# A change to a kernel

A Trainium2 kernel in raw Bass. Each change is traced through the code before it is run; then its result is given, and at the end why.

## The inputs

From the reference program:

~~~python
D_MODEL = 2048
BATCH = 1
SEQ = 256
DEPTH = 1
CHUNK = 64
EPS = 1e-6
M_HEADS = 4
M_DV = 256
M_DQK = 128
M_WIDTH = M_HEADS * M_DV
M_QK_WIDTH = M_HEADS * M_DQK
C_WIDTH = 1024
C_GROUPS = 8
C_KERNEL = 3
D_FF = 5504
F_KERNEL = 3
SPLIT_SIZES = (M_QK_WIDTH, M_QK_WIDTH, M_WIDTH, M_WIDTH, M_HEADS, M_HEADS,
               C_WIDTH, C_WIDTH, C_WIDTH, D_MODEL, D_MODEL)
IN_WIDTH = sum(SPLIT_SIZES)
F_GATE_OFFSET = 2 * M_QK_WIDTH + 2 * M_WIDTH + M_HEADS
DEPTH_2 = 2
N_MIXERS = 2
NORM_EPS = 1e-6
GLA_HEADS = 4
GLA_QK = D_MODEL // 2
GLA_V = D_MODEL
GLA_DK = GLA_QK // GLA_HEADS
GLA_DV = GLA_V // GLA_HEADS
GLA_GATE_RANK = 16
GLA_GATE_TAU = 16.0
GLA_CHUNK = 64
GLA_IN = 2 * GLA_QK + 2 * GLA_V + GLA_GATE_RANK
MLA_HEADS = 16
MLA_Q_RANK = 512
MLA_KV_RANK = 512
MLA_NOPE = 128
MLA_ROPE = 64
MLA_V = 128
MLA_WIDTH = MLA_HEADS * MLA_V
MLA_IN = MLA_Q_RANK + MLA_KV_RANK + MLA_ROPE + MLA_WIDTH
ROPE_THETA = 10000.0
Q_BLOCK = 128
_drawn_inputs = setup_inputs
def setup_inputs(seed=0):
    out = dict(first_inputs(seed))
    for name, value in second_inputs(seed + 1).items():
        if name != "x":
            out[name + "_2"] = value
    return out
def setup_inputs(seed=0):
    import zlib
    import numpy as np
    out = dict(_drawn_inputs(seed))
    spreads = {}
    factors = {'mlstm_head_g': 4.639, 'norm_ffn_g': 2.7, 'ffn_conv_b': 2.699}
    for name, (base, spread) in spreads.items():
        noise = np.random.default_rng([zlib.crc32(name.encode()), seed]).standard_normal(out[name].shape)
        drawn = base * np.exp(spread * noise) if base else spread * noise
        out[name] = __import__('jax').numpy.asarray(drawn.astype(out[name].dtype))
    for name, factor in factors.items():
        out[name] = (out[name] * factor).astype(out[name].dtype)
    return out
~~~

## The kernel

This version passes the check below. Parts that the changes do not touch are left out, as marked.

~~~python
from contextlib import ExitStack
import concourse.bass as bass
from concourse import mybir
P = 128
T = 256
D = 2048
KT = D // P
CHUNK = 64
PI = 3.14159265358979
PI_INSIDE = 3.1415925
EPS = 1e-6
M_HEADS, M_DV, M_DQK = 4, 256, 128
# ... lines 13 to 15 left out
G_HEADS, G_DK, G_DV, G_RANK, G_TAU = 4, 256, 512, 16, 16.0
A_HEADS, A_RANK, A_NOPE, A_ROPE, A_V = 16, 512, 128, 64, 128
A_TILES = A_RANK // P
HALF = A_ROPE // 2
UNIT = 1024
RING = 4
FREE = 1
LINE = 256
PHASES = [
    ("gates", 1, 2, 0, 0, 0),
    ("mix", M_HEADS, 24, 5, 5, 1),
    ("merge", KT // 2, 12, 4, 4, 0),
    ("wout", KT // 2, 4, 1, 1, 0),
    ("wup", F_TILES, 4, 1, 1, 0),
    ("wdown", KT // 2, 12, 1, 1, 0),
    ("rank", 1, 2, 0, 1, 0),
# ... lines 32 to 38 stand in the diff
N_CHUNKS = sum(n * units for _, n, units, *_ in PHASES) // 2
PARAMS = [
    ("g_mix", KT), ("g_ffn", KT), ("g_out", KT), ("g_pre0", KT), ("g_post0", KT), ("g_pre1", KT),
    ("g_post1", KT), ("b_gate", 1), ("b_mix", M_HEADS * 10), ("b_merge", 2 * KT), ("g_head", 8),
    ("w_conv", 3 * C_TILES), ("w_ffn", 8 * F_TILES), ("g_gla", G_DV // P), ("g_latent", 8),
    ("inv_freq", 1),
]
N_PARAMS = sum(n for _, n in PARAMS)
def program(nc, x_in, stream_in, params_in, v_bias_in, gk2_in, positions_in, out):
# ... lines 48 to 59 left out
    def unit_of(name, i, j):
        start, per = base[name]
        k = start[0] + j
        if i is None:
            return k, k % RING, k // RING
        assert per[0] % RING == 0
        return i * per[0] + k, k % RING, i * (per[0] // RING) + k // RING
    ctx = ExitStack()
    with ctx:
        def sb(name, shape, dt=fp32):
            return ctx.enter_context(nc.sbuf_tensor(name, shape, dt))
        def sem(name):
            return ctx.enter_context(nc.semaphore(name))
# ... lines 73 to 77 left out
        raw = sb("raw", [P, RING, UNIT])
        w_hi = sb("w_hi", [P, RING, UNIT], fp32r)
        w_lo = sb("w_lo", [P, RING, UNIT], fp32r)
        apart = sb("apart", [P, LINE // 4 * 3 // 4])
        n_hi = sb("n_hi", [P, KT, T], fp32r)
        n_lo = sb("n_lo", [P, KT, T], fp32r)
        par = sb("par", [P, N_PARAMS])
        normed_at = -(-nc.sbuf_base // 32) * 32
        normed = sb("normed", [P, 4, T])
# ... lines 87 to 91 left out
        rstd = sb("rstd", [P, T])
        g_both = sb("g_both", [P, KT])
        ones = sb("ones", [P, P])
# ... lines 95 to 101 left out
        eps_eps_col = sb("eps_eps_col", [P, 1])
# ... lines 103 to 107 left out
            def place(self, name, shape, dt=fp32):
                n = 4
                for s in shape[1:]:
                    n *= s
                t = nc.alloc_sbuf_tensor_at(name, shape, dt, offset=self.at)
                self.at += -(-n // 32) * 32
                assert self.at <= arena_end, (name, self.at - arena_end)
                return t
# ... lines 116 to 167 left out
        squares_all = Arena(arena_start).place("squares_all", [P, KT, T])
# ... lines 169 to 225 left out
        y2_at = a.at
        y2 = a.place("y2", [P, KT, T])
        c_hi = a.place("c_hi", [P, 2 * A_TILES, T], fp32r)
        c_lo = a.place("c_lo", [P, 2 * A_TILES, T], fp32r)
        kr_m = a.place("kr_m", [P, 2, T])
        causal = a.place("causal", [P, 3 * P])
        rope_t = a.place("rope_t", [P, 4, T])
# ... lines 233 to 235 left out
        kr = Arena(a.at).place("kr", [P, 2, T])
        a_gate = a.place("a_gate", [P, 4, T])
        a_out = a.place("a_out", [P, 4, T])
        row_max = a.place("row_max", [P, 2, 2])
        neg_max = a.place("neg_max", [P, 2, 2])
        row_sum = a.place("row_sum", [P, 2, 2])
        row_inv = a.place("row_inv", [P, 2, 2])
# ... lines 243 to 253 stand in the diff
        va = a.place("va", [P, 2, 4 * A_V])
        logits = a.place("logits", [P, 2, 3 * P])
        probs = a.place("probs", [P, 2, 3 * P])
        a = Arena(square_at)
        pos_i = a.place("pos_i", [P, T], i32)
        ang = a.place("ang", [P, T])
        turns_i = Arena(square_at).place("turns_i", [P, T], i32)
# ... lines 261 to 267 left out
        def pcols(name):
            at = 0
            for n, k in PARAMS:
                if n == name:
                    return par[:, at:at + k]
                at += k
# ... lines 274 to 285 left out
        acc = [pb("acc0"), pb("acc1")]
        tok = [pb("tok0"), pb("tok1")]
        att = [pb(f"att{i}") for i in range(4)]
# ... lines 289 to 313 left out
        raw_ready = [sem("raw_ready0"), sem("raw_ready1")]
        hi_ready = sem("hi_ready")
        lo_ready = sem("lo_ready")
        unit_done = sem("unit_done")
        acc_taken = [used_sem("acc_taken0"), used_sem("acc_taken1")]
# ... lines 319 to 322 left out
        stat_ready = sem("stat_ready")
        std_ready = sem("std_ready")
# ... lines 325 to 393 left out
        oghi_ready = sem("oghi_ready")
        oglo_ready = used_sem("oglo_ready")
        oglo_ready_dve = used_sem("oglo_ready_dve")
        y_scaled = sem("y_scaled")
        x_new = sem("x_new")
        total_step_done = sem("total_step_done")
# ... lines 400 to 406 stand in the diff
        lstat_ready = sem("lstat_ready")
        lstd_ready = sem("lstd_ready")
        cnormed_ready = sem("cnormed_ready")
        chi_ready = sem("chi_ready")
        c_ready = sem("c_ready")
        krm_zero = sem("krm_zero")
# ... lines 413 to 428 left out
        def taken(eng, b, name, i, j):
            eng.wait_ge(acc_taken[b], FREE + count(1 + b, name, i, j + 1))
# ... lines 431 to 434 left out
        class Chain:
# ... lines 436 to 447 left out
            def step(self, ins):
                ins.then_inc(self.steps, 1)
                self.n += 1
            def wait(self):
                self.eng.wait_ge(self.steps, self.n if self.i is None else self.i * self.per + self.n)
            def link(self, ins):
                self.step(ins)
                self.wait()
        NORM = {n: k for k, n in enumerate(["mix", "ffn", "pre0", "out", "post0", "pre1", "post1"])}
        STAT = {n: k for k, n in enumerate(["mix", "ffn", "out", "post0", "pre1", "post1"])}
        STAT["pre0"] = STAT["out"]
        POOLED = {n: k for k, n in enumerate(["ffn", "out", "post0", "post1"])}
        UNSCALED = {n: k for k, n in enumerate(["mix", "ffn", "pre0", "pre1"])}
# ... lines 461 to 466 stand in the diff
            def load_x(g):
                sp.dma_start(x[:, 4 * g:4 * g + 4, :], x_in[:, 4 * g:4 * g + 4, :]).then_inc(x_loaded[g], 16)
            load_x(0)
            sp.dma_start(raw[:, 0, :], stream_in[0, :, 0:UNIT]).then_inc(first_loaded, 16)
            load_x(1)
            sp.dma_start(raw[:, 1, :], stream_in[1, :, 0:UNIT]).then_inc(raw_ready[0], 16)
            load_x(2)
            load_x(3)
            sp.dma_start(raw[:, 2:4, :], stream_in[0:2, :, UNIT:2 * UNIT].rearrange("u p n -> p u n"))\
                .then_inc(raw_ready[1], 16)
            sp.wait_ge(lo_ready, 2)
            sp.dma_start(raw[:, 0:2, :], stream_in[2].rearrange("p (u n) -> p u n", u=2)).then_inc(raw_ready[0], 16)
# ... lines 479 to 481 left out
            sp.wait_ge(lo_ready, 4)
            sp.dma_start(raw[:, 2:4, :], stream_in[3].rearrange("p (u n) -> p u n", u=2)).then_inc(raw_ready[1], 16)
            def load(n, slot, source):
                sp.wait_ge(lo_ready, 2 * n - 2)
                sp.dma_start(raw[:, 2 * slot:2 * slot + 2, :],
                             stream_in[source].rearrange("p (u n) -> p u n", u=2)).then_inc(raw_ready[slot], 16)
# ... lines 488 to 493 left out
            for half in range(2):
                for c in range(2):
                    sp.wait_ge(lo_ready, 2 * (latent_at + 2 * half + c) - 2)
                    sp.dma_start(raw[:, 2 * c:2 * c + 2, :],
                                 stream_in[latent_at + 2 * c:latent_at + 2 * c + 2, :, half * UNIT:(half + 1) * UNIT]
                                 .rearrange("u p n -> p u n")).then_inc(raw_ready[c], 16)
# ... lines 500 to 514 left out
        def _(pe):
            def unit(name, i, j):
                u, s, _ = unit_of(name, i, j)
                pe.wait_ge(lo_ready, u + 1)
                return s
            def bank(b, name, i, j):
                uses = count(1 + b, name, i, j)
                if i is not None or uses:
                    pe.wait_ge(acc_taken[b], FREE + uses)
                return acc[b]
            def tile(out, s, c, hi, lo, k, first, last):
                wc = slice(c * P, (c + 1) * P)
                nc.tensor.matmul(out, w_hi[:, s, wc], hi[:, k, :], start=first, stop=False)
                nc.tensor.matmul(out, w_hi[:, s, wc], lo[:, k, :], start=False, stop=False)
                return nc.tensor.matmul(out, w_lo[:, s, wc], hi[:, k, :], start=False, stop=last)
            def feature_tile(name, i, j, b, use, hi, lo, wait_act=None, ready=(), unscaled=None, between=None,
                             within=None):
                o = bank(b, name, i, use)[:, 0:T]
                for n in range(2):
                    s = unit(name, i, j + n)
                    for c in range(8):
                        if wait_act is not None and c % 4 == 0:
                            four = wait_act * KT // 4 + 2 * n + c // 4 + 1
                            pe.wait_ge(act_ready, 3 * four)
                            pe.wait_ge(act_ready_dve, four)
                        if unscaled is not None:
                            pe.wait_ge(xlo_ready, UNSCALED[unscaled] * KT + 8 * n + c + 1)
                        if c % 4 == 0:
                            for signal, per in ready:
                                pe.wait_ge(signal, FREE + (8 * n + c + 4) // per)
                        if 8 * n + c == 12 and within is not None:
                            within()
                        last = tile(o, s, c, hi, lo, 8 * n + c, n + c == 0, 8 * n + c == KT - 1)
                    last.then_inc(unit_done, 1)
                    if n == 0 and between is not None:
                        between()
            def token_tiles(name, i, j, units, per_unit, width, hi, lo, k0=0, between=None):
# ... lines 552 to 555 left out
                for n in range(units):
# ... lines 557 to 569 left out
                    last.then_inc(unit_done, 1)
# ... lines 571 to 671 left out
            with pe.Fori(0, KT // 2) as i:
                for m in range(2):
                    feature_tile("merge", i, 6 * m, 1, 2 * m, n_hi, n_lo)
                    feature_tile("merge", i, 6 * m + 2, 0, 2 * m, n_hi, n_lo)
                    for n, (hi, lo) in enumerate(((hm_hi, hm_lo), (yc_hi, yc_lo))):
# ... lines 677 to 684 left out
                        last.then_inc(unit_done, 1)
# ... lines 686 to 696 left out
            with pe.Fori(0, KT // 2) as i:
                for m in range(2):
                    o = bank(1 - m, "wdown", i, 0)[:, 0:T]
                    for n in range(6):
# ... lines 701 to 704 left out
                        last.then_inc(unit_done, 1)
# ... lines 706 to 712 left out
            def scale_column():
                pe.wait_ge(rstd_ready, NORM["pre0"] + 1)
# ... lines 715 to 719 left out
            def gate_logits():
                taken(pe, 1, "rank", None, 0)
                pe.wait_ge(gk2_loaded, 16)
                pe.wait_ge(std_ready, NORM["out"] + 1)
# ... lines 724 to 729 left out
            def gla(i):
                first = isinstance(i, int)
# ... lines 732 to 742 left out
                for kc in range(4):
                    part = slice(CHUNK * (kc % 2), CHUNK * (kc % 2 + 1))
# ... lines 745 to 761 left out
                feature_tile("gla", i, 16, 0, 2, n_hi, n_lo)
                pe.wait_ge(at_ready, 5 * i + 5)
                pe.wait_ge(tok_taken, FREE + 2 * count(3, "gla", i, 1))
                for v in range(4):
                    o = att[1 + v // 2][:, (v % 2) * T:(v % 2 + 1) * T]
                    vv = slice(v * P, (v + 1) * P)
# ... lines 768 to 770 left out
                feature_tile("gla", i, 18, 1, 2, n_hi, n_lo)
                feature_tile("gla", i, 20, 0, 3, n_hi, n_lo)
                pe.wait_ge(osumlo_ready, FREE + i + 1)
                split_sum(osum_hi, osum_lo).then_inc(ostat_ready, 1)
                feature_tile("gla", i, 22, 1, 3, n_hi, n_lo)
            gla(0)
            with pe.Fori(1, G_HEADS) as i:
                gla(i)
            with pe.Fori(0, KT // 2) as i:
                for m in range(2):
                    feature_tile("glaout", i, 2 * m, m, 0, og_hi, og_lo,
# ... lines 782 to 799 stand in the diff
            bank(1, "latent", None, 0)
            pe.wait_ge(tok_taken, FREE + 2 * count(3, "latent", None, 0))
            for half in range(2):
                for step in range(10):
                    for t, late in ((0, 0), (1, 0), (2, 2)):
                        if 0 <= step - late < 8:
                            early_block(t, half, step - late)
                for c in range(8):
                    early_block(3, half, c)
            def late_tile(t, between):
                for half in range(2):
                    s = unit("latent", None, 2 * t + half)
                    for c in range(8):
# ... lines 813 to 831 stand in the diff
                s = unit("mla", i, j)
                for c in range(8):
                    m, k = divmod(c, A_TILES)
                    last = tile(o[:, m * T:(m + 1) * T], s, c, c_hi, c_lo, k0 + k, k == 0,
                                k == A_TILES - 1)
                return last
            def scores(i, n):
                pe.wait_ge(qrope_ready, FREE + 8 * i + 4 * (n // 2 + 1))
                pe.wait_ge(ptr_ready, FREE + 4 * i + max(n - 1, 0))
                for t, (at, width) in enumerate(((0, P), (P, T))):
                    tt = slice(t * P, (t + 1) * P)
                    o = att[n % 2][:, at:at + width]
# ... lines 844 to 861 left out
            with pe.Fori(0, A_HEADS // 4) as i:
                last = pair_tile(i, 0, 0, 0, 0)
                unit("mla", i, 1)
                last.then_inc(unit_done, 2)
                for n in range(2):
                    pair_tile(i, 2 * n + 2, 1, n, 0).then_inc(unit_done, 1)
                    pair_tile(i, 2 * n + 3, 0, n + 1, A_TILES).then_inc(unit_done, 1)
# ... lines 869 to 896 left out
        def _(act):
            chain = Chain(act, act_step)
            def split(name, i, j):
                u, s, use = unit_of(name, i, j + RING)
                high(u, s, use)
            def high(u, s, use):
                if s % 2 == 0:
                    act.wait_ge(raw_ready[s // 2], 16 * use + 16)
                if not isinstance(u, int) or u >= RING:
                    act.wait_ge(unit_done, u - RING + 1)
                nc.scalar.activation(w_hi[:, s, :], raw[:, s, :], ACT.Copy).then_inc(hi_ready, 1)
            def unit_is_done(name, i, j):
                act.wait_ge(unit_done, unit_of(name, i, j)[0] + 1)
# ... lines 910 to 915 left out
            def norm_std(n, total=att[3][:, 0:T], bias=eps_col[:, :]):
                act.wait_ge(stat_ready, STAT[n] + 1)
                nc.scalar.activation(std[:, :], total, ACT.Sqrt, bias=bias, scale=1.0 / D)\
                    .then_inc(std_ready, 1)
            act.dma_start(par[:, :], params_in).then_inc(loaded, 16)
            eps = eps_col[:, :]
# ... lines 922 to 924 left out
            def first_high(k):
                if k % 4 == 0:
                    act.wait_ge(x_loaded[k // 4], 16)
                nc.scalar.activation(n_hi[:, k, :], x[:, k, :], ACT.Identity,
                                     scale=pcols("g_mix")[:, k:k + 1]).then_inc(xhi_ready, 1)
            def first_squares(g):
                nc.scalar.activation(squares_all[:, 4 * g:4 * g + 4, :], x[:, 4 * g:4 * g + 4, :],
                                     ACT.Square).then_inc(squares_ready, 1)
            for k in range(KT):
                if k == 2:
                    act.wait_ge(first_loaded, 16)
                    nc.scalar.activation(w_hi[:, 0, :], raw[:, 0, :], ACT.Copy).then_inc(hi_ready, 1)
                if k == 6:
                    act.wait_ge(raw_ready[0], 16)
                    nc.scalar.activation(w_hi[:, 1, :], raw[:, 1, :], ACT.Copy).then_inc(hi_ready, 1)
# ... lines 940 to 947 left out
            def gate_rows():
                act.wait_ge(gates_taken, 2)
                nc.scalar.activation(i_row[0:32, :], i_row[0:32, :], ACT.Identity,
                                     bias=pcols("b_gate")[0:32, :]).then_inc(row_pre, 1)
                chain.link(nc.scalar.activation(f_row[32:64, :], f_row[32:64, :], ACT.Identity,
                                                bias=pcols("b_gate")[32:64, :]))
# ... lines 954 to 961 left out
            def mix(i):
                first = isinstance(i, int)
                late = LATE if first else 0
                for j in range(24):
                    if j == (12 if first else 5):
# ... lines 967 to 972 left out
                        nc.scalar.activation(decay[:, 2, :], att[1][:, P:T], ACT.Exp, scale=-1.0,
                                             bias=a_col[:, 1:2])
# ... lines 975 to 983 left out
                    if j == 16 + late:
                        act.wait_ge(hstat_ready, i + 1)
                        nc.scalar.activation(h_std[:, :], att[3][:, 0:T], ACT.Sqrt, bias=eps,
                                             scale=1.0 / M_DV).then_inc(hstd_ready, 1)
# ... lines 988 to 1005 left out
                    if j == (7 if first else 1):
                        taken(act, 1, "mix", i, 0)
                        nc.scalar.activation(qT[:, :], qT[:, :], ACT.Identity,
                                             bias=par_mix[:, i, 0:1]).then_inc(qk_ready, 1)
                    if j == (7 if first else 3):
                        taken(act, 0, "mix", i, 0)
                        nc.scalar.activation(kT[:, :], kT[:, :], ACT.Identity,
                                             bias=par_mix[:, i, 1:2]).then_inc(qk_ready, 1)
                    if j in (9, 11):
                        n = (j - 9) // 2
                        taken(act, 1 - n, "mix", i, 1)
                        nc.scalar.activation(sig_o[:, n, :], sig_o[:, n, :], ACT.Sigmoid,
                                             bias=par_mix[:, i, 2 + n:3 + n]).then_inc(sigo_ready, 1)
                    if j in (13, 19):
                        n = (j - 13) // 6
                        taken(act, 1 - n, "mix", i, 2 + n)
                        nc.scalar.activation(cc[:, :], cc[:, :], ACT.Identity,
                                             bias=par_mix[:, i, 4 + 3 * n:5 + 3 * n]).then_inc(cc_ready, 1)
# ... lines 1024 to 1030 left out
            with act.Fori(0, KT // 2) as i:
                for j in range(12):
# ... lines 1033 to 1038 left out
                    if jj in (1, 3):
# ... lines 1040 to 1042 left out
                        nc.scalar.activation(gate[:, :], gate[:, :], ACT.Sigmoid,
                                             bias=par_merge[:, i, 2 * m + n:2 * m + n + 1])\
# ... lines 1045 to 1048 left out
            def residual_squares(name, n, per, scale, gain=None):
                def body(i, last):
                    for j in range(per):
                        if j in (per // 2 - 1, per - 1):
# ... lines 1053 to 1056 left out
                            nc.scalar.activation(n_hi[:, 2 * i + m, :], x[:, 2 * i + m, :], ACT.Identity,
                                                 scale=scale[:, i, m:m + 1]).then_inc(xhi_ready, 1)
# ... lines 1059 to 1076 left out
            def up_linear(i, n):
# ... lines 1078 to 1082 left out
                nc.scalar.activation((f_gate, f_val)[n][:, :], f_pre[:, n, :], ACT.Identity,
                                     bias=par_ffn[:, i, 4 * n + 3:4 * n + 4],
                                     scale=par_ffn[:, i, 4 * n + 2:4 * n + 3]).then_inc(flin_ready, 1)
# ... lines 1086 to 1104 left out
            act.wait_ge(rstd_ready, NORM["pre0"] + 1)
# ... lines 1106 to 1120 left out
            def gla(i):
                for j in range(24):
                    if isinstance(i, int) and j in (1, 2):
                        gate_logs(((0,), (1, 2, 3))[j - 1])
                    if j == 4:
# ... lines 1126 to 1128 left out
                        nc.scalar.activation(e_pos[:, :, :], gcum[:, i, :, :], ACT.Exp,
                                             scale=1.0 / G_TAU).then_inc(decays_ready, 1)
                        nc.scalar.activation(e_neg[:, :, :], gcum[:, i, :, :], ACT.Exp,
                                             scale=-1.0 / G_TAU).then_inc(decays_ready, 1)
                        act.wait_ge(to_end_ready, i + 1)
                        nc.scalar.activation(e_end[:, :, :], to_end[:, :, :], ACT.Exp,
                                             scale=1.0 / G_TAU).then_inc(decays_ready, 1)
# ... lines 1136 to 1144 left out
                    if j == 20:
                        act.wait_ge(osum_ready, i + 1)
                        act.wait_ge(osumlo_ready, FREE + i)
                        nc.scalar.activation(osum_hi[:, :], o_sum[:, :], ACT.Copy).then_inc(osumhi_ready, 1)
                    if j == 22:
                        act.wait_ge(ostat_ready, i + 1)
                        nc.scalar.activation(o_std[:, :], att[3][:, 0:T], ACT.Sqrt, bias=eps,
                                             scale=1.0 / G_DV).then_inc(ostd_ready, 1)
# ... lines 1153 to 1168 left out
            def mixer_output(name, n, gain, to, flip):
                def body(i, last):
                    for j in range(4):
                        if j in (1, 3):
# ... lines 1173 to 1176 left out
                            nc.scalar.activation(to[:, 2 * i + m, :], acc[b][:, 0:T], ACT.Identity,
                                                 scale=gains(gain)[:, i, m:m + 1])\
                                .then_inc(acc_taken[b], 1)
# ... lines 1180 to 1192 left out
            def new_high(q):
                act.wait_ge(x_new, q + 1)
                for k in piece(q):
                    nc.scalar.activation(n_hi[:, k, :], x[:, k, :], ACT.Identity,
                                         scale=pcols("g_pre1")[:, k:k + 1]).then_inc(xhi_ready, 1)
            def new_squares(q):
                for k in piece(q):
                    nc.scalar.activation(squares_all[:, k, :], x[:, k, :], ACT.Square)\
                        .then_inc(squares_ready, 1)
            for q in range(PIECES):
                new_high(q)
                if q == 5:
                    split("latent", None, 0)
                    split("latent", None, 1)
                if q in (6, 7):
                    split("latent", None, q - 4)
                if q:
                    new_squares(q - 1)
# ... lines 1211 to 1247 stand in the diff
            for j in (1, 2, 3):
                split("krope", None, j)
            with act.Fori(0, A_HEADS // 4) as i:
                for j in range(16):
                    if j in (2, 4):
                        n = j // 2 - 1
                        unit_is_done("mla", i, j)
                        nc.scalar.activation(qn[:, 2 * n:2 * n + 2, :], acc[1][:, :], ACT.Copy)\
                            .then_inc(acc_taken[1], 1)
                    if j == 0:
                        unit_is_done("mla", i, j)
                        act.wait_ge(qrope_ready, FREE + 8 * i)
                        nc.scalar.activation(q_r[:, :, :], acc[0][:, :], ACT.Copy)\
                            .then_inc(acc_taken[0], 1)
                    if j == 7:
                        unit_is_done("mla", i, j)
                        for t in range(2):
                            nc.scalar.activation(va[:, t, :], tok[t][:, :], ACT.Copy).then_inc(tok_taken, 1)
                    if j in (6, 12):
                        for n in range((j - 6) // 3, (j - 6) // 3 + 2):
                            act.wait_ge(neg_ready, 4 * i + n + 1)
                            for t, blocks in enumerate((slice(0, P), slice(P, 3 * P))):
# ... lines 1270 to 1292 left out
        def _(dve):
            chain = Chain(dve, dve_step)
            def split(name, i, j):
                u, s, _ = unit_of(name, i, j + RING)
                rest(u, s)
            def rest(u, s):
                dve.wait_ge(hi_ready, u + 1)
                nc.vector.tensor_tensor(w_lo[:, s, :], raw[:, s, :], w_hi[:, s, :].bitcast(fp32),
                                        ALU.subtract).then_inc(lo_ready, 1)
            def unit_is_done(name, i, j):
                dve.wait_ge(unit_done, unit_of(name, i, j)[0] + 1)
            def norm_rstd(n):
                dve.wait_ge(std_ready, NORM[n] + 1)
                nc.vector.reciprocal(rstd[:, :], std[:, :]).then_inc(rstd_ready, 1)
                dve.wait_ge(rstd_ready, NORM[n] + 1)
            dve.wait_ge(loaded, 16)
            def first_low(k):
                dve.wait_ge(xhi_ready, k + 1)
                nc.vector.scalar_tensor_tensor(
                    out=n_lo[:, k, :], in0=x[:, k, :], scalar=pcols("g_mix")[:, k:k + 1],
                    in1=n_hi[:, k, :].bitcast(fp32), op0=ALU.mult, op1=ALU.subtract).then_inc(xlo_ready, 1)
            def squares_step(n, ready, wide, at):
# ... lines 1315 to 1317 left out
                nc.vector.tensor_tensor(squares_all[:, 0:wide, :], squares_all[:, 0:wide, :],
                                        squares_all[:, at:at + wide, :], ALU.add).then_inc(msum_added, 1)
# ... lines 1320 to 1334 left out
            def gate_rows():
                dve.wait_ge(unit_done, 3)
# ... lines 1337 to 1404 left out
            def mix(i):
                first = isinstance(i, int)
                late = LATE if first else 0
                for j in range(24):
# ... lines 1409 to 1452 left out
                    if j == 10 + late:
# ... lines 1454 to 1457 left out
                        for v in range(2):
                            ins = nc.vector.tensor_tensor(h[:, v, :], att[1][:, v * T:(v + 1) * T],
# ... lines 1460 to 1521 left out
            def unscaled_low(n, i, m, scale):
                at = UNSCALED[n] * KT
# ... lines 1524 to 1615 left out
            def gla(i):
                first = isinstance(i, int)
# ... lines 1618 to 1625 left out
                for j in range(24):
# ... lines 1627 to 1687 left out
                    if j == 16:
                        dve.wait_ge(gscores_ready, i + 1)
                        nc.vector.tensor_copy(a_t[:, 0, P:T], att[0][:, P:T]).then_inc(at_ready, 1)
                        for s in range(2):
                            for p, lo, hi in ((CHUNK, 0, CHUNK), (P, CHUNK, P)):
                                at = s * P
                                nc.vector.copy_predicated(
                                    a_t[0:p, s, at + lo:at + hi], kept[0:p, lo:hi].bitcast(i32),
                                    att[0][0:p, s * T + at + lo:s * T + at + hi]).then_inc(at_ready, 1)
                    if j == 20:
                        dve.wait_ge(osumhi_ready, i + 1)
                        nc.vector.tensor_tensor(osum_lo[:, :], o_sum[:, :], osum_hi[:, :].bitcast(fp32),
                                                ALU.subtract).then_inc(osumlo_ready, 1)
# ... lines 1701 to 1714 left out
                    if first and j == 3:
                        dve.wait_ge(std_ready, NORM["out"] + 1)
# ... lines 1717 to 1725 left out
            def add_normed(n, source):
                norm_rstd(n)
                both = rstd[:, :].rearrange("p (o t) -> p o t", o=1).to_broadcast([P, 2, T])
                def four(g):
                    for half in range(2):
                        dve.wait_ge((x_added_pool, x_added)[half], FREE + g)
# ... lines 1732 to 1747 left out
            dve.wait_ge(rstd_ready, NORM["out"] + 1)
# ... lines 1749 to 1758 left out
            def scaled(q):
                tiles = slice(piece(q)[0], piece(q)[-1] + 1)
                at = q % 2 if q < 2 else 2 * (q % 2)
# ... lines 1762 to 1767 left out
            def new_x(q, tiles, part):
                dve.wait_ge(y_scaled, q + 1)
                nc.vector.tensor_tensor(x[:, tiles, :], x[:, tiles, :], part, ALU.add).then_inc(x_new, 1)
            def new_low(q):
                for k in piece(q):
                    dve.wait_ge(xhi_ready, UNSCALED["pre1"] * KT + k + 1)
                    nc.vector.scalar_tensor_tensor(
                        out=n_lo[:, k, :], in0=x[:, k, :], scalar=pcols("g_pre1")[:, k:k + 1],
                        in1=n_hi[:, k, :].bitcast(fp32), op0=ALU.mult, op1=ALU.subtract)\
                        .then_inc(xlo_ready, 1)
            for q in range(PIECES):
                tiles, part = scaled(q)
                if q >= 2:
                    new_low(q - 1)
                new_x(q, tiles, part)
# ... lines 1783 to 1786 left out
                if q == 6:
                    split("latent", None, 0)
                    split("latent", None, 1)
                if q >= 7:
                    split("latent", None, q - 5)
            new_low(PIECES - 1)
            def latent_normed(n):
                dve.wait_ge(lstd_ready, n + 1)
                chain.link(nc.vector.reciprocal(l_rstd[:, n, :], l_std[:, n, :]))
                for k in range(A_TILES * n, A_TILES * (n + 1)):
# ... lines 1797 to 1803 stand in the diff
                for k in range(A_TILES * n, A_TILES * (n + 1)):
                    dve.wait_ge(chi_ready, k + 1)
                    nc.vector.tensor_tensor(c_lo[:, k, :], normed[:, k % 4, :], c_hi[:, k, :].bitcast(fp32),
                                     ALU.subtract).then_inc(c_ready, 1)
            def total_step(n, wide):
# ... lines 1809 to 1819 stand in the diff
            total_step(0, 8).then_inc(total_step_done, 1)
            split("latent", None, 6)
            total_step(1, 4).then_inc(total_step_done, 1)
            total_step(2, 2).then_inc(total_step_done, 1)
            split("latent", None, 7)
            total_step(3, 1).then_inc(total_ready, 1)
# ... lines 1826 to 1855 stand in the diff
                at = A_ROPE * (n % 2)
                nc.vector.tensor_tensor(to[at:at + HALF, :], rope_t[rows, 0, :], rope_t[rows, 1, :],
                                        ALU.subtract).then_inc(ready, 1)
# ... lines 1859 to 1869 stand in the diff
            dve.wait_ge(krm_ready, 4)
            dve.wait_ge(causal_ready, 3)
            with dve.Fori(0, A_HEADS // 4) as i:
                chain.loop(i, 2 + 4 * 2)
                for j in range(16):
                    if j in (3, 5):
                        n = j // 2 - 1
                        unit_is_done("mla", i, j)
                        nc.vector.tensor_copy(kn[:, 2 * n:2 * n + 2, :], acc[0][:, :])\
                            .then_inc(acc_taken[0], 1)
                    if j == 1:
                        taken(dve, 0, "mla", i, 0)
                        chain.step(nc.vector.tensor_tensor(rope_t[:, 0, :], q_r[:, 0, :], cosine[:, :],
                                                           ALU.mult))
                        chain.step(nc.vector.tensor_tensor(rope_t[:, 1, :], q_r[:, 1, :], sine[:, :],
# ... lines 1885 to 1891 left out
                    if j in (6, 12):
                        first = 2 * (j // 12)
# ... lines 1894 to 1909 left out
                    if j in (9, 11, 13, 15):
# ... lines 1911 to 1913 left out
                        nc.vector.tensor_tensor(a_gate[:, n, :], acc[b][:, 0:T], rstd[:, :], ALU.mult)\
                            .then_inc(acc_taken[b], 1)
# ... lines 1916 to 1932 left out
        def _(pool):
            chain = Chain(pool, pool_step)
            gp = nc.gpsimd
            def add_squares(n, with_gain=False):
# ... lines 1937 to 1942 left out
                def add(i, m):
                    pool.wait_ge(sq_ready, 2 * i + (k * KT + m + 1))
                    pool.wait_ge(sq_added, FREE + 2 * i + (k * KT + m))
                    ins = gp.tensor_tensor(sumsq[:, :], sumsq[:, :], square[:, m, :], ALU.add)
                    if with_gain:
                        ins = gp.tensor_tensor(sumsq_g[:, :], sumsq_g[:, :], square_g[:, m, :], ALU.add)
# ... lines 1949 to 1969 left out
            gp.memset(eps_col[:, :], EPS).then_inc(const_ready, 1)
# ... lines 1971 to 1973 left out
            gp.memset(ones[:, :], 1.0).then_inc(const_ready, 1)
# ... lines 1975 to 1979 left out
            def head_squares(i):
                pool.wait_ge(hsq_ready, i + 1)
                gp.tensor_tensor(h_sum[:, :], h_sq[:, 0, :], h_sq[:, 1, :], ALU.add).then_inc(hsum_ready, 1)
# ... lines 1983 to 2027 left out
            with pool.Fori(0, G_HEADS) as i:
                taken(pool, 0, "gla", i, 1)
                taken(pool, 1, "gla", i, 1)
# ... lines 2031 to 2035 left out
                chain.link(gp.tensor_tensor(o_sum2[:, :, :], o_sq[:, 0:2, :], o_sq[:, 2:4, :], ALU.add))
                gp.tensor_tensor(o_sum[:, :], o_sum2[:, 0, :], o_sum2[:, 1, :], ALU.add)\
                    .then_inc(osum_ready, 1)
                pool.wait_ge(oghi_ready, 4 * i + 2)
                gp.tensor_tensor(og_lo[:, bass.ds(4 * i, 2), :], o_norm[:, 0:2, :],
                                 og_hi[:, bass.ds(4 * i, 2), :].bitcast(fp32), ALU.subtract)\
                    .then_inc(oglo_ready, 1)
# ... lines 2043 to 2049 stand in the diff
            for b in (0, 2):
                d = causal[:, b * P:(b + 1) * P]
# ... lines 2052 to 2064 stand in the diff
                taken(pool, 0, "mla", i, 0)
                pool.wait_ge(qrope_ready, FREE + 8 * i)
                gp.tensor_tensor(rope_t[:, 2, :], q_r[:, 1, :], cosine[:, :], ALU.mult)\
                    .then_inc(qprod_ready, 1)
                gp.tensor_tensor(rope_t[:, 3, :], q_r[:, 0, :], sine[:, :], ALU.mult)\
                    .then_inc(qprod_ready, 1)
                for n in range(4):
                    pool.wait_ge(inv_ready, 4 * i + n + 1)
                    chain.step(gp.tensor_tensor(
# ... lines 2074 to 2079 left out
                for n in range(4):
                    pool.wait_ge(mohi_ready, 4 * i + n + 1)
                    gp.tensor_tensor(mo_lo[:, 4 * i + n, :], a_out[:, n, :],
                                     mo_hi[:, 4 * i + n, :].bitcast(fp32), ALU.subtract)\
# ... lines 2084 to 2087 left out
def kernel(**inputs):
# ... lines 2089 to 2093 left out
    ins = {n: nc.dram_tensor(n, v.shape, mybir.dt.from_np(v.dtype), kind="ExternalInput").ap()
# ... lines 2095 to 2099 left out
def lay_out(a):
# ... lines 2101 to 2108 left out
    at = [0, 0]
# ... lines 2110 to 2162 left out
    for half in range(2):
# ... lines 2164 to 2171 left out
        for half in range(2):
# ... lines 2173 to 2214 left out
~~~

## The check

Each version is built for the chip and then run in the instruction-level simulator with its race detector on. The run must end, and the outputs must be finite and agree with the reference within bounds. A version can fail by a data race, a semaphore race, a deadlock, NaN or inf, wrong values, a read of memory that it has not written, or a refusal by the build. The simulator fills memory that was never written with NaN and refuses most reads of bytes that still belong to an earlier tile. The race detector takes semaphore waits and drains, with what follows from them, as order. Queue order serves between TensorE's matmuls and transposes, except in the row-tile case below; on another engine it does not order a compute instruction's write after an earlier compute instruction's read, whatever the distance. It also counts as data races, when nothing orders them, two engines on one PSUM bank and 32-partition quadrant, reads included; two matmuls from different row tiles of one tiling mode into one bank and quadrant; and two Pool instructions in which different Q7 cores both read or both write the same 16 partitions, the cores being counted from each operand's start partition. A wait on an engine's compute instruction covers its earlier compute instructions. Most reads of SBUF or PSUM bytes last written under another tensor's name are refused, padding included.

## Change 1, to the kernel above

~~~diff
--- before.py
+++ after.py
@@ -32,7 +32,7 @@
     ("gla", G_HEADS, 24, 4, 4, 1),
     ("glaout", KT // 2, 4, 1, 1, 0),
     ("latent", 1, 16, 0, 0, 0),
-    ("krope", 1, 4, 1, 1, 0),
+    ("krope", 1, 4, 1, 0, 0),
     ("mla", A_HEADS // 4, 16, 5, 4, 1),
     ("mlaout", KT // 2, 4, 1, 1, 0),
 ]
@@ -243,11 +243,11 @@
         psum_hi = Arena(square_at).place("psum_hi", [P, T], fp32r)
         psum_lo = Arena(square_at + 4 * T).place("psum_lo", [P, T], fp32r)
         a = Arena(y2_at)
-        latent = a.place("latent", [P, 2 * A_TILES, T])
-        l_square = a.place("l_square", [P, 2, T])
+        l_square = a.place("l_square", [P, 2 * A_TILES, T])
         l_sumsq = a.place("l_sumsq", [P, 2, T])
         l_std = a.place("l_std", [P, 2, T])
         l_rstd = a.place("l_rstd", [P, 2, T])
+        eps_latent = a.place("eps_latent", [P, P])
         a = Arena(y2_at)
         q_r = a.place("q_r", [P, 2, T])
         q_rope = a.place("q_rope", [P, 2, T])
@@ -400,7 +400,6 @@
         total_ready = sem("total_ready")
         psumhi_ready = sem("psumhi_ready")
         psumlo_ready = sem("psumlo_ready")
-        latent_ready = sem("latent_ready")
         lsquare_ready = sem("lsquare_ready")
         agate_ready = sem("agate_ready")
         lsq_added = sem("lsq_added")
@@ -461,6 +460,12 @@
         def piece(q):
             return (q,) if q < 2 else (2 * q - 2, 2 * q - 1)
         PIECES = KT // 2 + 1
+        def latent_out(k):
+            return (acc[0], acc[1], tok[0], tok[1], att[0], att[1], att[2], acc[1])[k][:, 0:T]
+        def latent_total(n):
+            return (tok[0][:, T:2 * T], att[3][:, 0:T])[n]
+        def rope_columns(t, at):
+            return t.rearrange("p (c n) -> p c n", n=P)[:, :, at * A_ROPE:(at + 1) * A_ROPE]
         LATE = 6
         @block.sync
         def _(sp):
@@ -782,18 +787,22 @@
                                  ready=((oglo_ready, 4), (oglo_ready_dve, 4)))
             norm_sum("post0")
             def latent_sum(n):
-                pe.wait_ge(lsq_added, A_TILES * (n + 1))
+                pe.wait_ge(lsq_added, (3, 5)[n])
+                pe.wait_ge(total_ready, 1)
+                pe.wait_ge(std_ready, NORM["pre1"] + n)
+                o = latent_total(n)
+                nc.tensor.matmul(o, ones[:, :], l_sumsq[:, n, :], start=True, stop=False)
+                last = nc.tensor.matmul(o, eps_latent[:, :], squares_all[:, 0, :], start=False, stop=n == 0)
                 if n:
-                    pe.wait_ge(lstd_ready, 1)
-                nc.tensor.matmul(att[3][:, 0:T], ones[:, :], l_sumsq[:, n, :], start=True, stop=True)\
-                    .then_inc(lstat_ready, 1)
-            latent_bank = (acc[0], acc[1], tok[0], tok[1], att[0], att[1], att[2], acc[1])
+                    pe.wait_ge(lsquare_ready, 2 * A_TILES)
+                    last = nc.tensor.matmul(o, ones[:, :], l_square[:, 2 * A_TILES - 1, :], start=False, stop=True)
+                last.then_inc(lstat_ready, 1)
             def early_block(t, half, c):
                 k = 8 * half + c
                 s = unit("latent", None, 4 * half + t)
                 if t == 0:
                     pe.wait_ge(xlo_ready, UNSCALED["pre1"] * KT + k + 1)
-                last = tile(latent_bank[t][:, 0:T], s, c, n_hi, n_lo, k, k == 0, k == KT - 1)
+                last = tile(latent_out(t), s, c, n_hi, n_lo, k, k == 0, k == KT - 1)
                 if c == 7:
                     last.then_inc(unit_done, 1)
             bank(0, "latent", None, 0)
@@ -813,19 +822,28 @@
                         if (half, c) == (1, 4):
                             between()
                         k = 8 * half + c
-                        last = tile(latent_bank[t][:, 0:T], s, c, n_hi, n_lo, k, k == 0, k == KT - 1)
+                        last = tile(latent_out(t), s, c, n_hi, n_lo, k, k == 0, k == KT - 1)
                     last.then_inc(unit_done, 1)
             def norm_sum_pre1():
                 pe.wait_ge(psumlo_ready, 1)
                 split_sum(psum_hi, psum_lo).then_inc(stat_ready, 1)
+                latent_sum(0)
             late_tile(4, lambda: None)
             late_tile(5, norm_sum_pre1)
             late_tile(6, lambda: None)
-            pe.wait_ge(latent_ready, 2)
-            late_tile(7, lambda: latent_sum(0))
-            feature_tile("krope", None, 0, 0, 0, n_hi, n_lo, between=lambda: latent_sum(1))
-            pe.wait_ge(latent_ready, 2 * A_TILES)
-            feature_tile("krope", None, 2, 1, 0, n_hi, n_lo)
+            pe.wait_ge(cnormed_ready, 2)
+            late_tile(7, lambda: None)
+            def rope_keys():
+                o = bank(0, "krope", None, 0)[:, 0:T]
+                for half in range(2):
+                    unit("krope", None, 2 + half)
+                    for c in range(8):
+                        if (half, c) == (1, 4):
+                            latent_sum(1)
+                        k = 8 * half + c
+                        last = tile(o, half, c, n_hi, n_lo, k, k == 0, k == KT - 1)
+                    last.then_inc(unit_done, (1, 3)[half])
+            rope_keys()
             def pair_tile(i, j, b, use, k0):
                 pe.wait_ge(c_ready, k0 + A_TILES)
                 o = bank(b, "mla", i, use)
@@ -1211,37 +1229,43 @@
             new_squares(PIECES - 1)
             def latent_std(n):
                 act.wait_ge(lstat_ready, n + 1)
-                nc.scalar.activation(l_std[:, n, :], att[3][:, 0:T], ACT.Sqrt, bias=eps,
-                                     scale=1.0 / A_RANK).then_inc(lstd_ready, 1)
+                nc.scalar.activation(l_std[:, n, :], latent_total(n), ACT.Sqrt, bias=eps_eps_col[:, :], scale=1.0 / A_RANK).then_inc(lstd_ready, 1)
             def latent_high(n):
                 for k in range(A_TILES * n, A_TILES * (n + 1)):
                     act.wait_ge(cnormed_ready, k + 1)
                     nc.scalar.activation(c_hi[:, k, :], normed[:, k % 4, :], ACT.Copy)\
                         .then_inc(chi_ready, 1)
+            def rope_split(j):
+                u, s, use = unit_of("krope", None, j)
+                if s % 2 == 0:
+                    act.wait_ge(raw_ready[s // 2], 16 * use + 16)
+                act.wait_ge(unit_done, u - RING + 1)
+                nc.scalar.activation(rope_columns(w_hi[:, j % 2, :], j // 2), rope_columns(raw[:, s, :], 0),
+                                     ACT.Copy).then_inc(hi_ready, 1)
             def latent_square(k):
-                act.wait_ge(latent_ready, k + 1)
-                if k >= 2:
-                    act.wait_ge(lsq_added, k - 1)
-                nc.scalar.activation(l_square[:, k % 2, :], latent[:, k, :], ACT.Square)\
-                    .then_inc(lsquare_ready, 1)
+                unit_is_done("latent", None, 4 + k if k < 4 else 2 * k + 1)
+                nc.scalar.activation(l_square[:, k, :], latent_out(k), ACT.Square).then_inc(lsquare_ready, 1)
             for j in (4, 5, 6, 7):
                 split("latent", None, j)
+            for k in range(4):
+                latent_square(k)
             act.wait_ge(total_ready, 1)
             nc.scalar.activation(psum_hi[:, :], squares_all[:, 0, :], ACT.Copy).then_inc(psumhi_ready, 1)
-            for j in (8, 9, 10):
-                split("latent", None, j)
+            latent_square(4)
+            split("latent", None, 8)
+            split("latent", None, 9)
             norm_std("pre1")
+            latent_std(0)
+            split("latent", None, 10)
+            latent_square(5)
             split("latent", None, 11)
-            for k in range(6):
-                latent_square(k)
-            split("latent", None, 12)
-            split("latent", None, 13)
+            latent_high(0)
+            rope_split(0)
+            rope_split(1)
             latent_square(6)
-            latent_std(0)
-            split("latent", None, 14)
-            latent_high(0)
+            rope_split(2)
+            rope_split(3)
             latent_square(7)
-            split("latent", None, 15)
             latent_std(1)
             split("krope", None, 0)
             latent_high(1)
@@ -1797,7 +1821,7 @@
                     if k >= 4:
                         dve.wait_ge(c_ready, k - 3)
                     nc.vector.scalar_tensor_tensor(
-                        out=normed[:, k % 4, :], in0=latent[:, k, :],
+                        out=normed[:, k % 4, :], in0=latent_out(k),
                         scalar=pcols("g_latent")[:, k:k + 1], in1=l_rstd[:, n, :],
                         op0=ALU.mult, op1=ALU.mult).then_inc(cnormed_ready, 1)
             def latent_low(n):
@@ -1809,11 +1833,6 @@
                 dve.wait_ge(total_step_done, n)
                 return nc.vector.tensor_tensor(squares_all[:, 0:wide, :], squares_all[:, 0:wide, :],
                                                squares_all[:, wide:2 * wide, :], ALU.add)
-            def evicted(k):
-                unit_is_done("latent", None, 4 + k if k < 4 else 2 * k + 1)
-                b = (acc[0], acc[1], tok[0], tok[1], att[0], att[1], att[2], acc[1])[k]
-                nc.vector.tensor_tensor(latent[:, k, :], b[:, 0:T], rstd[:, :], ALU.mult)\
-                    .then_inc(latent_ready, 1)
             split("latent", None, 4)
             split("latent", None, 5)
             dve.wait_ge(squares_ready, KT // 4 + KT)
@@ -1826,30 +1845,29 @@
             dve.wait_ge(psumhi_ready, 1)
             nc.vector.tensor_tensor(psum_lo[:, :], squares_all[:, 0, :], psum_hi[:, :].bitcast(fp32),
                                     ALU.subtract).then_inc(psumlo_ready, 1)
+            def rope_split(j):
+                u, s, _ = unit_of("krope", None, j)
+                dve.wait_ge(hi_ready, u + 1)
+                nc.vector.tensor_tensor(rope_columns(w_lo[:, j % 2, :], j // 2), rope_columns(raw[:, s, :], 0),
+                                        rope_columns(w_hi[:, j % 2, :].bitcast(fp32), j // 2), ALU.subtract)                    .then_inc(lo_ready, 1)
             for j in (8, 9, 10):
                 split("latent", None, j)
+            latent_normed(0)
+            split("latent", None, 11)
             norm_rstd("pre1")
-            for k in range(5):
-                evicted(k)
-            split("latent", None, 11)
-            evicted(5)
-            split("latent", None, 12)
-            evicted(6)
-            split("latent", None, 13)
-            latent_normed(0)
-            split("latent", None, 14)
-            evicted(7)
+            rope_split(0)
             latent_low(0)
-            split("latent", None, 15)
+            for j in (1, 2, 3):
+                rope_split(j)
             latent_normed(1)
             split("krope", None, 0)
+            unit_is_done("krope", None, 3)
+            for half in range(2):
+                rows = slice(half * A_ROPE, (half + 1) * A_ROPE)
+                last = nc.vector.tensor_tensor(kr[0:A_ROPE, half, :], acc[0][rows, 0:T], rstd[rows, :], ALU.mult)
+            last.then_inc(acc_taken[0], 1)
             latent_low(1)
             for j in (1, 2, 3):
-                if j in (1, 3):
-                    n = j // 2
-                    unit_is_done("krope", None, j)
-                    nc.vector.tensor_tensor(kr[:, n, :], acc[n][:, 0:T], rstd[:, :], ALU.mult)\
-                        .then_inc(acc_taken[n], 1)
                 split("krope", None, j)
             def rotated(n, to, ready):
                 rows = slice(HALF * n, HALF * (n + 1))
@@ -1859,11 +1877,11 @@
                 nc.vector.tensor_tensor(to[at + HALF:at + A_ROPE, :], rope_t[rows, 2, :],
                                         rope_t[rows, 3, :], ALU.add).then_inc(ready, 1)
             taken(dve, 0, "krope", None, 0)
-            taken(dve, 1, "krope", None, 0)
             dve.wait_ge(rope_ready, 2)
             dve.wait_ge(krm_zero, 1)
             for n, (part, angle) in enumerate(((0, cosine), (1, sine), (1, cosine), (0, sine))):
-                chain.step(nc.vector.tensor_tensor(rope_t[:, n, :], kr[:, part, :], angle[:, :], ALU.mult))
+                chain.step(nc.vector.tensor_tensor(rope_t[0:A_ROPE, n, :], kr[0:A_ROPE, part, :],
+                                                   angle[0:A_ROPE, :], ALU.mult))
             chain.wait()
             for n in range(2):
                 rotated(n, kr_m[:, n, :], krm_ready)
@@ -2043,7 +2061,7 @@
                 chain.done(G_HEADS)
             add_squares("post0")
             pool.wait_ge(x_new, PIECES)
-            chain.link(gp.memset(l_sumsq[:, :, :], 0.0))
+            chain.step(gp.memset(eps_latent[:, :], EPS * A_RANK / D))
             chain.step(gp.memset(causal[:, :], 0.0))
             gp.memset(kr_m[:, :, :], 0.0).then_inc(krm_zero, 1)
             chain.wait()
@@ -2052,13 +2070,16 @@
                 gp.affine_select(out=d, in_=d, compare_op=ALU.is_ge, fill=-1e30, base=0,
                                  pattern=[[-1, P]], channel_multiplier=1).then_inc(causal_ready, 1)
             gp.memset(row_max[:, :, :], 0.0).then_inc(causal_ready, 1)
-            for k in range(2 * A_TILES):
-                pool.wait_ge(lsquare_ready, k + 1)
-                if k:
-                    pool.wait_ge(lsq_added, k)
-                n = k // A_TILES
-                gp.tensor_tensor(l_sumsq[:, n, :], l_sumsq[:, n, :], l_square[:, k % 2, :], ALU.add)\
-                    .then_inc(lsq_added, 1)
+            added = 0
+            for n in range(2):
+                first = n * A_TILES
+                for k in range(first + 1, first + A_TILES - n):
+                    pool.wait_ge(lsquare_ready, k + 1)
+                    so_far = l_square[:, first, :] if k == first + 1 else l_sumsq[:, n, :]
+                    if added:
+                        pool.wait_ge(lsq_added, added)
+                    gp.tensor_tensor(l_sumsq[:, n, :], so_far, l_square[:, k, :], ALU.add).then_inc(lsq_added, 1)
+                    added += 1
             pool.wait_ge(krm_ready, 4)
             with pool.Fori(0, A_HEADS // 4) as i:
                 chain.loop(i, 4)
~~~

### Trace

1. Hunks in order.
- PHASES: krope's acc[1] use count goes 1→0.
- Buffers at y2_at: `latent` is dropped, `l_square` grows to 8 tiles, `eps_latent` [P,P] is new.
- Semaphore `latent_ready` is removed. Helpers `latent_out`, `latent_total` and `rope_columns` are added.
- PE: `latent_sum` takes three or two matmuls into tok[0] upper half or att[3], and `rope_keys` is one tile in acc[0] from weight slots 0 and 1.
- ACT: squares come straight from PSUM, with a new order and `rope_split`.
- DVE: normed reads PSUM, `evicted` is gone, `kr` is made in two 64-row halves, and `rope_t` uses 64 rows.
- Pool: memset of `eps_latent`, then 5 adds instead of 8.

2. Space. `l_square` takes 0..8192 from y2_at. `l_sumsq`, `l_std` and `l_rstd` reach 14336, and `eps_latent` ends at 14848, inside y2's 16384. Is `y`, on the same bytes, dead by then? ACT passed `x_new` for every q in `new_high`, and Pool waits `x_new` PIECES. That closes `y`.

3. Could early `l_square` writes hit `squares_all`, still live then? The old `l_sumsq` memset at y2_at+10240 already ran while squares were being filled, and `y`, on the same bytes, is written while og is read. Nothing printed shows an overlap, so no fault can be drawn.

4. Arithmetic. Let l be the raw product. The target is l·r/sqrt(mean(l²)r²+eps) = l/sqrt(mean(l²)+eps(mean(x²)+eps)). The matmul of `EPS * A_RANK / D` with `squares_all[:, 0, :]` gives eps·512/2048·Σx². Scaled by 1/512 this is eps·mean(x²). The bias `eps_eps_col` supplies eps² by its name; its memset is left out. The result is right.

5. Add counts. For n=0, k=1,2,3 gives 3 adds. For n=1, range(5,7) gives 2, total 5. PE waits (3,5), and tile 7 enters by matmul after `lsquare_ready` 8. First adds read `l_square[first]`, so the missing memset is harmless. `eps_latent` precedes the adds on Pool, so lsq_added 3 covers it.

6. tok[0] holds latent 2 and total 0 in one bank. Is the PE write there ordered against ACT's square 2? lsq_added 3 follows lsquare_ready 4, so all four squares are done. `start=True` clears bits, not data, as the Trainium skill's PSUM page says, and latent 2's group is complete. DVE's normed(2) waits lstd_ready 1, after ACT's read of the total. No collision.

7. att[3] for total 1: the wait is std_ready ≥ 5+1, so ACT's pre1 read is over. For n=0 the wait is 5, already reached after post0, hence no cycle with pre1.

8. acc[1] is reused for tile 7. PE waits `cnormed_ready` 2, so DVE has read tiles 0 and 1. cnormed implies lstd 1 and therefore squares 0..3. The same wait frees acc[0] for `rope_keys`, whose own bank wait is old.

9. Does mla overwrite acc[1] before normed(7) reads it, now that krope contributes no acc_taken[1]? PE's first mla tile is `pair_tile(i, 0, 0, 0, 0)`, waiting acc_taken[0] from the `kr` product. On DVE that follows `latent_normed(1)`, and a wait covers earlier DVE instructions. ACT's square 7 precedes lsquare_ready 8. The tok and att banks gain the same order.

10. Unit numbers, with L the start of latent. ACT rope_split(0..3) are units L+16..L+19, waiting unit_done L+13..L+16. Splits 0 and 2 write columns 0:64 and 64:128 of slot 0, and 1 and 3 those of slot 1. Slot 0's last reader is unit L+12, freed at L+13; slot 1's is L+13, freed at L+14. PE waits lo_ready L+19 for half 0, covering splits 0 to 2, and L+20 for half 1. Increments 1 then 3 take unit_done from L+16 to L+17 to L+20. The next ACT split (L+20, slot 0) needs L+17, when half 0 is finished. Split L+21 (slot 1) needs L+18, met only after half 1. Counts close exactly.

11. Raw slots: krope's first load needs lo_ready L+14 (DVE split 9), the second L+16 (split 11). Both come before DVE's rope splits.

12. Deadlock walk.
- PE late_tile(4) needs lo of units 8 and 9, given early.
- Mid tile 5, PE waits psumlo and lsq 3. ACT gives squares 0..3 after units 4..7, then psum_hi; DVE then gives psumlo.
- ACT square 4 needs unit 9. Splits 8 and 9 need unit_done L+9 and L+10. Then come std and latent_std(0), fed by tile 5's middle.
- Split 10 needs L+11, square 5 unit 11, split 11 L+12.
- DVE splits 8..10, normed(0) and split 11 follow. latent_high(0) needs cnormed 4, which DVE gives before split 11.
- rope_split 0 and 1 need units 12 and 13 done; tile 6's weights come from DVE splits 8 and 9.
- Tile 7 needs splits 10 and 11. rope_split 2 and 3 need units 14 and 15. Square 7 follows, then PE's latent_sum(1), latent_std(1) and DVE normed(1).
- DVE normed(1) wants c_ready 1..4, given by latent_low(0). No loop.

13. ACT and DVE on one bank: normed(4..7) starts after lstd 2, which ACT raises after all squares. ACT square 5 or 6 (att[1], att[2]) beside DVE normed(0) (acc, tok) touches separate banks.

14. Rope keys. `rotated` reads rows 0:32 and 32:64 only, so the first 64 columns of each old 128-column tile suffice. Part 0 lands on PSUM rows 0:64, part 1 on 64:128. The DVE product takes PSUM and `rstd` both at row 64 and writes `kr` at row 0; one PSUM input is legal. `rope_t` reads `kr[0:A_ROPE]`, all written. The single increment on the second product covers the first, and `taken(dve, 0, ...)` waits for it.

15. l_square and eps_latent versus mla's aliases: ACT's q_r write waits for an mla unit, after PE's latent_sum(1) in queue order, whose inputs required Pool's adds. `squares_all` is now read late by PE. Tensors ACT writes before then include c_hi, placed beyond y2, and weight slots. The arena's head is left out.

16. Weighing. No printed line yields a race, a cycle or a wrong value. The riskiest access is mla's write of acc[1] without a krope count, closed by the acc_taken[0] increment placed after `latent_normed(1)`. Second is the early `l_square` write relative to unseen placements. The forecast is a pass.

Verdict before the run: it passes the check (chance of passing: 82 in 100).

### Result

The version passed the check. It also gave the right result on a Trainium2 chip.

## Why change 1 passed

A near version failed with a data race:

~~~text
PsumBankConflict: PSUM bank conflict (core 0): Activation READ(att3) and the earlier PE WRITE(att3) both use PSUM bank 7, partitions 0-31, and nothing orders them: the earlier instruction is PE instruction #14813 and engine Activation is only synchronized with PE instructions through #14811.
Prior Instruction I-4801 :  PE Matmult out=[dt.float32@att3_set+256:[[512, 128], [1, 256]]] in=[dt.float32@squares_all_98_set:[[4096, 128], [1, 256]], dt.float32@eps_latent_169_set:[[128, 128], [1, 128]]] start_tensor_calc=False stop_tensor_calc=True tile_size=(128, 128) tile_position=(0, 0)  update:S[lstat_ready]++1
[cut]
~~~

From that version to this one:

~~~diff
--- before.py
+++ after.py
@@ -462,7 +462,7 @@
         PIECES = KT // 2 + 1
         def latent_out(k):
-            if k == 2 * A_TILES - 1:
-                return att[2][:, T:2 * T]
-            return (acc[0], acc[1], tok[0], tok[1], att[0], att[1], att[2])[k][:, 0:T]
+            return (acc[0], acc[1], tok[0], tok[1], att[0], att[1], att[2], acc[1])[k][:, 0:T]
+        def latent_total(n):
+            return (tok[0][:, T:2 * T], att[3][:, 0:T])[n]
         def rope_columns(t, at):
             return t.rearrange("p (c n) -> p c n", n=P)[:, :, at * A_ROPE:(at + 1) * A_ROPE]
@@ -791,5 +791,5 @@
                 pe.wait_ge(total_ready, 1)
                 pe.wait_ge(std_ready, NORM["pre1"] + n)
-                o = att[3][:, (1 - n) * T:(2 - n) * T]
+                o = latent_total(n)
                 nc.tensor.matmul(o, ones[:, :], l_sumsq[:, n, :], start=True, stop=False)
                 last = nc.tensor.matmul(o, eps_latent[:, :], squares_all[:, 0, :], start=False, stop=n == 0)
@@ -832,7 +832,7 @@
             late_tile(5, norm_sum_pre1)
             late_tile(6, lambda: None)
+            pe.wait_ge(cnormed_ready, 2)
             late_tile(7, lambda: None)
             def rope_keys():
-                pe.wait_ge(cnormed_ready, 1)
                 o = bank(0, "krope", None, 0)[:, 0:T]
                 for half in range(2):
@@ -1230,6 +1230,5 @@
             def latent_std(n):
                 act.wait_ge(lstat_ready, n + 1)
-                nc.scalar.activation(l_std[:, n, :], att[3][:, (1 - n) * T:(2 - n) * T], ACT.Sqrt,
-                                     bias=eps_eps_col[:, :], scale=1.0 / A_RANK).then_inc(lstd_ready, 1)
+                nc.scalar.activation(l_std[:, n, :], latent_total(n), ACT.Sqrt, bias=eps_eps_col[:, :], scale=1.0 / A_RANK).then_inc(lstd_ready, 1)
             def latent_high(n):
                 for k in range(A_TILES * n, A_TILES * (n + 1)):
~~~

The delicate place is the PSUM bank of the first latent total. PE writes it in `latent_sum(0)`, directly after the `split_sum` that raises `stat_ready`. On that signal, ACT's `norm_std("pre1")` starts reading `att[3][:, 0:T]`. For n=0 the wait `std_ready, NORM["pre1"] + n` asks for 5, which post0 already gave, so it does not order that read.

The near version put total 0 in `att[3][:, (1 - n) * T:(2 - n) * T]`, the upper half of the same bank. The message names `att3_set+256`, the `eps_latent` matmul with stop True, so n=0. ACT is ordered only through #14811 and the write is #14813. The ACT read is likely `norm_std("pre1")`, which the message does not print. Disjoint columns do not help: the message and the Trainium skill's PSUM page both guard bank and quadrant.

Here `latent_total(0)` is `tok[0][:, T:2 * T]`. That bank's other readers are ordered: `lsq_added` 3 implies ACT's square 2 is done, and DVE's `latent_normed(0)` waits for `lstd_ready` 1. Total 1 stays in att[3], behind `std_ready` 6.

Tile 7 also moved from att[2]'s upper half, beside ACT's square 6 (a likely second conflict, not run), to acc[1] behind `cnormed_ready` 2.

The trace in hindsight. The forecast was right. Steps 6 and 7 decided it: step 6 orders both readers of tok[0]'s bank around the write of total 0, and step 7 shows that only total 1 uses att[3], at `std_ready` 6. Step 8 closes tile 7's reuse of acc[1]. Recounted: adds 3 and 2, `unit_done` L+16, L+17, L+20, arena end 14848. 

Step 16 ranked mla's write of acc[1] as riskiest; the near run points instead to the bank of total 0, which steps 6 and 7 had closed. Steps 3 and 15 rested on the left-out head of the arena, and step 4 on the unseen memset of `eps_eps_col`; the result settles the doubt about the arena for this version.

To carry over. When a PSUM result moves into a bank that another engine still reads, check every reader of the whole bank, not only of its columns, and compute whether each wait's value falls after that read or was already met by an earlier phase.
